# A change to a kernel

A Trainium2 kernel in raw Bass for eight cores. Each change is traced through the code before it is run; then its result is given, and at the end why.

## The inputs

From the reference program:

~~~python
D_MODEL = 1024
BATCH = 1
SEQ = 1024
DEPTH = 1
D_MIX = D_MODEL
D_ATTN = D_MIX // 2
D_CONV = D_MIX - D_ATTN
HEAD_DIM = 64
N_HEADS = D_ATTN // HEAD_DIM
CONV_GROUP = 64
N_CONV_GROUPS = D_CONV // CONV_GROUP
DILATED_CONFIGS = ((128, 1), (512, 4), (2048, 16))
BAND_BLOCK = 128
CONV_WIDTH = 3
FFN_CONV_WIDTH = 3
D_FF = 2816
EPS = 1e-6
kernel_name = "hybrid_dilated_attn_shortconv_convffn"
_drawn_inputs = setup_inputs
def setup_inputs(seed: int = 0) -> dict:
    key = jax.random.key(seed)
    ks = jax.random.split(key, 12)
    f32 = jnp.float32
    n = jax.random.normal
    d_in = 3 * D_ATTN + 3 * D_CONV
    return {
        "x": n(ks[0], (BATCH, SEQ, D_MODEL), f32),
        "norm1_g": 1.0 + 0.02 * n(ks[1], (DEPTH, D_MODEL), f32),
        "w_in": n(ks[2], (DEPTH, D_MODEL, d_in), f32) * D_MODEL ** -0.5,
        "mix_conv_w": n(ks[3], (DEPTH, CONV_WIDTH, D_CONV), f32) * CONV_WIDTH ** -0.5,
        "attn_out_g": 1.0 + 0.02 * n(ks[4], (DEPTH, D_ATTN), f32),
        "conv_out_g": 1.0 + 0.02 * n(ks[5], (DEPTH, D_CONV), f32),
        "w_out": n(ks[6], (DEPTH, D_MIX, D_MODEL), f32) * D_MIX ** -0.5,
        "norm2_g": 1.0 + 0.02 * n(ks[7], (DEPTH, D_MODEL), f32),
        "ffn_up": n(ks[8], (DEPTH, D_MODEL, 2 * D_FF), f32) * D_MODEL ** -0.5,
        "ffn_conv_w": n(ks[9], (DEPTH, FFN_CONV_WIDTH, 2 * D_FF), f32) * FFN_CONV_WIDTH ** -0.5,
        "ffn_down": n(ks[10], (DEPTH, D_FF, D_MODEL), f32) * D_FF ** -0.5,
        "final_norm_g": 1.0 + 0.02 * n(ks[11], (D_MODEL,), f32),
    }
def setup_inputs(seed=0):
    import zlib
    import numpy as np
    out = dict(_drawn_inputs(seed))
    spreads = {}
    factors = {'attn_out_g': 5.34, 'conv_out_g': 5.09, 'norm2_g': 5.042, 'final_norm_g': 2.83}
    for name, (base, spread) in spreads.items():
        noise = np.random.default_rng([zlib.crc32(name.encode()), seed]).standard_normal(out[name].shape)
        drawn = base * np.exp(spread * noise) if base else spread * noise
        out[name] = __import__('jax').numpy.asarray(drawn.astype(out[name].dtype))
    for name, factor in factors.items():
        out[name] = (out[name] * factor).astype(out[name].dtype)
    return out
~~~

## The kernel

This version passes the check below. Parts that the changes do not touch are left out, as marked.

~~~python
from contextlib import ExitStack
import concourse.bass as bass
from concourse import mybir
F32 = mybir.dt.float32
F32R = mybir.dt.float32r
ALU = mybir.AluOpType
ACT = mybir.ActivationFunctionType
P = 128
CORES = 8
EPS = 1e-6
MASKED = -1e30
HALO = 2
OWN = P + HALO
# ... lines 14 to 20 stand in the diff
GROUPS = 4
NEAR = 2 * P
LOT = P // GROUPS
SPAN = LOT + HALO
SPREAD = GROUPS * SPAN
T_HEAD = 2 * GROUPS * SPAN + 2 * SPREAD
OUT_EARLY = 6
# ... lines 28 to 33 left out
WARM_UP = 12
def key_order(S):
    far = S - NEAR
    return [GROUPS * m + g for g in range(GROUPS) for m in reversed(range(far // GROUPS))] + list(range(far, S))
def mixer_steps(NJ):
    steps = [("ss",), ("K", 0, 0), ("pick",), ("K", 0, 1), ("p", "q", 0), ("vs", 0)]
    for j in range(1, NJ):
# ... lines 41 to 47 stand in the diff
            steps.append(("vs", j))
        steps.append(("tp", b))
    steps.pop()
# ... lines 51 to 78 stand in the diff
def mlp_steps(NI):
    steps = []
    for i in range(1, NI):
        steps += [("up", i, "g"), ("up", i, "v")]
        if i >= DOWN_LAG:
            steps.append(("down", i - DOWN_LAG))
        if i == DOWN_LAG:
            steps.append(("residual",))
    steps += [("down", i) for i in range(NI - DOWN_LAG, NI - SIDED)]
    return steps + [("side", i, hf) for hf in range(2) for i in range(NI - SIDED, NI)]
# ... lines 89 to 92 left out
def ring_banks(uses):
    last = {}
    plan = {}
    for n, use in enumerate(uses):
        banks = (2, 3, 4, 5) if use[0] in ("K", "p", "cst") else range(6)
# ... lines 98 to 104 left out
def build_program(nc, head_d, xt, xo, wv, wk, wa, wb, wd, params_d, gf, bias_d, halo_bias_d, out):
    KT, _, S = xt.shape
    D = KT * P
    NT = S // P
    HALF = S // 2
    DA = wv.shape[2]
    NJ = DA // P
# ... lines 112 to 115 left out
    steps = mix_steps + proj_steps + ffn_steps
    uses = [use for use in map(ring_use, steps) if use]
    number = {use: n for n, use in enumerate(uses)}
    banks_of = ring_banks(uses)
    q_tiles = [use for use in uses if use[:2] == ("p", "q")]
    conv_tiles = [use for use in uses if use[0] == "p" and use not in q_tiles]
    a_tiles = q_tiles + conv_tiles[B_FREE:B_FREE + A_RING]
    b_tiles = conv_tiles[:B_FREE] + conv_tiles[B_FREE + A_RING:] + [use for use in uses if use[0] in ("out", "up")]
    a_order = {(what, j): n for n, (what, j) in enumerate((w, j) for w in "qcub" for j in range(NJ))}
    tps = [s for s in mix_steps if s[0] in ("tp", "tph")]
    tp_number = {s: n for n, s in enumerate(tps)}
# ... lines 127 to 133 stand in the diff
            return scope.enter_context(nc.sbuf_tensor(name, shape, dt))
        def sem(name):
            return ctx.enter_context(nc.semaphore(name))
        ident = sb("ident", [P, P])
        mean_all = sb("mean_all", [P, P])
        mean_group = sb("mean_group", [P, P])
        NPAR = KT + 5 * NJ + 3 * 2 * NI
        params = sb("params", [P, NPAR])
        g2 = params[:, 0:KT]
        attn_g = params[:, KT:KT + NJ]
# ... lines 144 to 149 left out
        eps = sb("eps", [P, 1])
# ... lines 151 to 155 left out
        mix = sb("mix", [P, KT, OWN])
        final_ss = sb("final_ss", [P, 4])
        V = sb("V", [P, NT, DA])
        with ExitStack() as mixer:
            with ExitStack() as values:
                with ExitStack() as rows:
                    x_raw = sb("x_raw", [P, X_RING, S], F32, rows)
                sum_parts = sb("sum_parts", [P, X_RING, S], F32R, values)
                x_sq = sb("x_sq", [P, 3, S], F32, values)
                wv_raw = sb("wv_raw", [P, WV_RING, DA], F32, values)
                wv_hi = sb("wv_hi", [P, WV_RING, DA], F32R, values)
# ... lines 167 to 176 stand in the diff
            p_sum = sb("p_sum", [P, HEADS + 1], F32, mixer)
            p_inv = sb("p_inv", [P, HEADS + 1], F32, mixer)
            marker = sb("marker", [P, 1], F32, mixer)
            a_ring = sb("a_ring", [P, A_RING, KT, P], F32, mixer)
            with ExitStack() as split:
                h_hi = sb("h_hi", [P, KT, S], F32R, split)
                h_lo = sb("h_lo", [P, KT, S], F32R, split)
# ... lines 184 to 191 stand in the diff
            y_sq = sb("y_sq", [P, 2, OWN], F32, mixer)
            y_r = sb("y_r", [P, OWN], F32, mixer)
            sb("wd_room", [P, WD_ROOM], F32, mixer)
            b_early = sb("b_early", [P, B_EARLY, KT, P], F32, mixer)
        b_late = sb("b_late", [P, B_LATE, KT, P])
        xm = sb("xm", [P, KT, OWN])
        h2 = sb("h2", [P, KT, OWN])
        with ExitStack() as sums:
            xm_sq = sb("xm_sq", [P, KT, OWN], F32, sums)
        h2_norm = sb("h2_norm", [P, KT, OWN])
# ... lines 202 to 215 left out
        scores = [ctx.enter_context(nc.psum_tensor(f"score{n}", [P, S], F32)) for n in range(2)]
        rest = [ctx.enter_context(nc.psum_tensor(f"bank{n}", [P, 512], F32)) for n in range(4, 8)]
        banks = [t[:, n * HALF:(n + 1) * HALF] for t in scores for n in range(2)] + [t[:, :] for t in rest]
        score = scores[0]
        turn = banks[6]
        pv_bank = banks[7]
# ... lines 222 to 236 left out
        v_by_act, v_by_dve, v_scaled = sem("v_by_act"), sem("v_by_dve"), sem("v_scaled")
# ... lines 238 to 240 left out
        ring_full, ring_drained = sem("ring_full"), sem("ring_drained")
        pads_cleared = sem("pads_cleared")
        score_full, logits_ready = sem("score_full"), sem("logits_ready")
        exps_ready, probs_ready = sem("exps_ready"), sem("probs_ready")
        halo_full, halo_logits, halo_exps, halo_probs = (sem(n) for n in ("halo_full", "halo_logits", "halo_exps", "halo_probs"))
        probT_zeroed = sem("probT_zeroed")
        turn_full, turn_drained = sem("turn_full"), sem("turn_drained")
        pv_full, o_squared, o_stat, o_r_ready, pv_drained = (
            sem(n) for n in ("pv_full", "o_squared", "o_stat", "o_r_ready", "pv_drained"))
# ... lines 250 to 261 left out
        def own(h):
            return slice(HD, P) if h % 2 else slice(0, HD)
        def group_rows(g):
            return slice(g * P // GROUPS, (g + 1) * P // GROUPS)
        def group_keys(g):
            return slice(g * FAR, (g + 1) * FAR)
        def far_place(g, start):
            start += g % 2 * (2 * P - FAR)
            return slice(start, start + FAR)
        def by_group(t):
            return t.rearrange("p (i g) -> p g i", g=GROUPS)
        def spread(t):
            return t.rearrange("p (g r) -> p g r", r=SPAN)[:, :, 0:LOT]
        HALO_COL = (GROUPS - 1) * SPAN - HALO
        T_NEAR = 2 * GROUPS * SPAN
        def turned(t):
            if t >= 2 * (GROUPS - 1):
                at = T_NEAR + (t - 2 * (GROUPS - 1)) * SPREAD
                return slice(at, at + SPREAD - HALO), slice(0, SPREAD - HALO)
            seen = {0: (0, LOT), 1: (0, SPAN + LOT), 2: (SPAN, SPAN + LOT), 3: (2 * SPAN, 3 * SPAN), 4: (2 * SPAN, 4 * SPAN - HALO),
# ... lines 282 to 287 stand in the diff
        def pieces(k):
            return k + 2
        sum_hi, sum_lo = (sum_parts[:, k % X_RING, :] for k in (KT - 3, KT - 2))
        def x_load(k, part):
            if k == 0:
                return (head_in, x_rest_in)[first_row.index(part)], 16
# ... lines 294 to 298 left out
        def _(sp):
# ... lines 300 to 313 left out
            def load_a(n):
                _, what, j = a_tiles[n]
                if n >= A_RING:
                    sp.wait_ge(ring_full, number[a_tiles[n - A_RING]] + 1)
                sp.dma_start(a_ring[:, n % A_RING], wa[a_order[what, j]]).then_inc(a_in[n % A_RING], 16)
            def load_b(n):
                if n >= B_RING:
                    sp.wait_ge(ring_full, number[b_tiles[n - B_RING]] + 1)
# ... lines 322 to 341 left out
            sp.wait_ge(v_full, NT)
            sp.wait_ge(ss_split, 1)
            sp.dma_start(bias[:], bias_d).then_inc(bias_in, 16)
            sp.dma_start(halo_prob[:], halo_bias_d).then_inc(halo_in, 16)
# ... lines 346 to 349 left out
            sp.wait_ge(ring_full, number["K", NJ - 1, 1] + 1)
# ... lines 351 to 353 left out
            sp.wait_ge(logits_ready, HEADS)
            for n in range(B_EARLY, B_RING + B_FREE):
                load_b(n)
            sp.wait_ge(ring_full, number[conv_tiles[-1]] + 1)
            sp.wait_ge(pv_full, NJ)
# ... lines 359 to 371 left out
        def _(pool):
            made = 0
            def const(ins):
                nonlocal made
                made += 1
                ins.then_inc(consts, 1)
# ... lines 378 to 388 left out
            pool.wait_ge(ring_full, number["K", 0, 0] + 1)
            for h in range(HEADS):
                pool.memset(probT[:, h, :], 0.0).then_inc(probT_zeroed, 1)
        @block.scalar
        def _(act):
            chain = 0
            def rsqrt(dst, src, done, bias):
                nonlocal chain
                chain += 1
                act.activation(dst, src, ACT.Ln, bias=bias).then_inc(act_chain, 1)
                act.wait_ge(act_chain, chain)
                act.activation(dst, dst, ACT.Exp, scale=-0.5).then_inc(done, 1)
            def split_wk(j):
                act.wait_ge(wk_in, 16 * (j + 1))
                if j >= WK_RING:
                    act.wait_ge(ring_full, number["K", j - WK_RING, 1] + 1)
                act.activation(wk_hi[:, j % WK_RING], wk_raw[:], ACT.Copy).then_inc(wk_hi_made, 1)
            def split_wd(i):
# ... lines 407 to 409 left out
                act.activation(wd_hi[:, i % WD_RING], wd_raw[:, i % WD_RING], ACT.Copy).then_inc(wd_hi_made, 1)
            act.dma_start(wv_raw[:, 0, :], wv[0]).then_inc(wv_in[0], 16)
            act.preload_act_table_set("natural_log_exp_and_others")
            for k in range(KT):
                n = k % WV_RING
                if k >= 1:
# ... lines 416 to 418 left out
                    act.activation(wv_hi[:, n, :], wv_raw[:, n, :], ACT.Copy).then_inc(wv_hi_made, 1)
                for part in (first_row if k == 0 else whole):
                    act.wait_ge(*x_load(k, part))
                    act.activation(h_hi[:, k, part], x_piece(k, part), ACT.Copy, scale=g1[:, k:k + 1]).then_inc(h_hi_made, 1)
                if k >= 3:
                    act.wait_ge(ss_summed, k - 2)
                for part in (first_row if k == 0 else whole):
                    act.activation(x_sq[:, 0 if k == 0 else 1 + k % 2, part], x_piece(k, part), ACT.Square).then_inc(x_squared, 1)
# ... lines 427 to 430 left out
            act.activation(sum_hi, x_sq[:, 0, :], ACT.Copy).then_inc(ss_hi_made, 1)
            for s in range(0, NT, 2):
                act.wait_ge(v_full, s + 1)
                act.activation(V[:, s, :], banks[s], ACT.Copy).then_inc(v_by_act, 1)
            def mlp_tile(s):
# ... lines 436 to 441 left out
                else:
                    act.wait_ge(a_made, i + 1)
                    act.activation(a_hi[:, i, :], a_full[:, i % 2, :], ACT.Copy).then_inc(a_hi_made, 1)
            for s in steps:
                use = ring_use(s)
                if s[0] == "ss":
                    act.wait_ge(consts, ALL_CONSTS)
                    act.wait_ge(ss_full, 1)
                    rsqrt(rstd[:, :], score[:, :], rstd_ready, eps[:, 0:1])
                elif s[0] == "K":
                    _, j, hf = s
                    if hf == 0 and j < NJ - 1:
                        split_wk(j + 1)
                elif s[0] == "exp":
                    h = s[1]
                    act.wait_ge(logits_ready, h + 1)
                    rows = prob[:, h % PROB_RING, :]
                    act.activation(rows, rows, ACT.Exp, bias=m_neg[:, h:h + 1],
# ... lines 460 to 476 stand in the diff
                    act.wait_ge(probT_zeroed, h + 1)
                    act.activation(probT[:, h, T_NEAR:T_HEAD].rearrange("p (t g r) -> p t g r", t=2, r=SPAN)[:, :, :, 0:LOT],
                                   turn[:, 0:NEAR].rearrange("p (t g i) -> p t g i", t=2, g=GROUPS), ACT.Copy)
                    act.activation(probT[:, h, 0:T_NEAR].rearrange("p (g c r) -> p c g r", c=2, r=SPAN)[:, :, :, 0:LOT],
                                   turn[:, NEAR:WIDTH].rearrange("p (c g i) -> p c g i", c=2, g=GROUPS),
# ... lines 482 to 495 stand in the diff
                    act.activation(y[:, j % 2, :], cu[:, 2:WIDE], ACT.Copy, scale=mix_w[:, 2, j:j + 1]).then_inc(y_started, 1)
                elif s[0] == "p" and s[1] == "b":
                    j = s[2]
                    act.wait_ge(ring_drained, number[s] + 1)
                    act.activation(y_sq[:, j % 2, :], y[:, j % 2, :], ACT.Square).then_inc(y_squared, 1)
                elif s[0] == "cst":
                    j = s[1]
                    act.wait_ge(ring_full, number[s] + 1)
                    if j >= 1:
                        act.wait_ge(ring_drained, number["cst", j - 1] + 1)
                    rsqrt(y_r[:, :], banks[banks_of[s][0]][:, 0:OWN], y_r_ready, eps[:, 0:1])
                elif use and use[0] == "out":
                    d = s[1]
                    act.wait_ge(ring_drained, number[use] + 1)
                    act.activation(h2[:, d, :], xm[:, d, :], ACT.Copy, scale=g2[:, d:d + 1]).then_inc(h2_ready, 1)
                    act.activation(xm_sq[:, d, :], xm[:, d, :], ACT.Square).then_inc(xm_squared, 1)
# ... lines 512 to 521 left out
            for hf in range(2):
                act.wait_ge(down_full, hf + 1)
                squares = (h2, h2_norm)[hf].rearrange("p k t -> p (k t)")[:, 0:HALF]
                act.activation(squares, down_banks[hf], ACT.Square, scale=float(D) ** -0.5,
                               accum_out=final_ss[:, hf:hf + 1]).then_inc(final_squared, 1)
# ... lines 527 to 531 left out
            act.activation(result[:, DVE_OUT:D], result[:, DVE_OUT:D], ACT.Copy, scale=final_ss[:, 3:4]).then_inc(second_ready, 1)
# ... lines 533 to 535 left out
        def _(dve):
            chain = 0
            def link(ins):
                nonlocal chain
                chain += 1
                ins.then_inc(dve_chain, 1)
                return chain
# ... lines 543 to 551 left out
            for k in range(KT):
# ... lines 553 to 561 left out
                for m, part in enumerate(first_row if k == 0 else whole):
                    dve.wait_ge(h_hi_made, m + 1 if k == 0 else pieces(k))
                    dve.scalar_tensor_tensor(out=h_lo[:, k, part], in0=x_piece(k, part), scalar=g1[:, k:k + 1],
                                             in1=h_hi[:, k, part].bitcast(F32), op0=ALU.mult, op1=ALU.subtract).then_inc(h_made, 1)
                if k >= 1:
# ... lines 567 to 569 left out
                    dve.tensor_tensor(x_sq[:, 0, :], x_sq[:, 0, :], x_sq[:, 1 + k % 2, :], ALU.add).then_inc(ss_summed, 1)
# ... lines 571 to 573 left out
            for s in range(1, NT, 2):
                dve.wait_ge(v_full, s + 1)
                dve.tensor_copy(V[:, s, :], banks[s]).then_inc(v_by_dve, 1)
            def mlp_tile(s):
# ... lines 578 to 580 left out
                dve.wait_ge(ring_full, number[use] + 1)
# ... lines 582 to 591 left out
                for tap in (1, 0):
                    dve.wait_ge(dve_chain, made)
                    ins = dve.scalar_tensor_tensor(out=zw, in0=p[:, tap:tap + P], scalar=ffn_w[:, tap, tile:tile + 1],
# ... lines 595 to 597 left out
                ins.then_inc(ring_drained, 1)
# ... lines 599 to 601 left out
                else:
                    dve.wait_ge(silu_done, i + 1)
                    dve.wait_ge(ring_drained, number[use] + 1)
                    dve.tensor_tensor(a_full[:, n, :], act_z[:, n, :], zw, ALU.mult).then_inc(a_made, 1)
                    if i >= SPLIT_LAG:
                        split_wd(i - SPLIT_LAG)
            def add_squares(d):
# ... lines 609 to 611 left out
                dve.tensor_tensor(xm_sq[:, 0, :], xm_sq[:, 0, :], xm_sq[:, d, :], ALU.add).then_inc(squares_summed, 1)
            def low_part(i):
                dve.wait_ge(a_hi_made, i + 1)
                dve.tensor_tensor(a_lo[:, i, :], a_full[:, i % 2, :], a_hi[:, i, :].bitcast(F32),
                                  ALU.subtract).then_inc(a_lo_made, 1)
            for s in steps:
                use = ring_use(s)
                p = banks[banks_of[use][0]] if use else None
                if use and use[0] != "up":
# ... lines 621 to 628 stand in the diff
                    for k in range(KT):
                        ins = dve.scalar_tensor_tensor(out=h_own[:, k, :], in0=x_own[:, k, :], scalar=g1[:, k:k + 1],
                                                       in1=rstd[:, WIDE0:S], op0=ALU.mult, op1=ALU.mult)
                    ins.then_inc(h_own_ready, 1)
                elif s[0] == "pick":
                    diagonal = mix.rearrange("p k t -> p (k t)")[:, 0:S].rearrange("p (t q) -> p t q", q=P)
                    picked = link(dve.tensor_tensor(diagonal, rstd[:, :].rearrange("p (t q) -> p t q", q=P),
                                                    ident[:, :].unsqueeze(1).broadcast_to([P, NT, P]), ALU.mult))
                    dve.wait_ge(dve_chain, picked)
                    read_off = link(dve.tensor_reduce(rstd_col[:, :], diagonal, mybir.AxisListType.X, ALU.add))
                elif s[0] == "vs":
                    if s[1] == 0:
                        dve.wait_ge(dve_chain, read_off)
                        dve.wait_ge(v_by_act, NT // 2)
                        dve.wait_ge(v_by_dve, NT // 2)
                    for t in range(s[1] * NT // (NJ - 1), (s[1] + 1) * NT // (NJ - 1)):
                        ins = dve.tensor_scalar(V[:, t, :], V[:, t, :], rstd_col[:, t:t + 1], None, ALU.mult)
                    ins.then_inc(v_scaled, 1)
                elif s[0] == "K":
                    _, j, hf = s
                    dve.tensor_tensor(half(keys[:, j, :], hf), p, half(rstd, hf), ALU.mult).then_inc(ring_drained, 1)
                    if hf == 0 and j < NJ - 1:
                        split_wk(j + 1)
                elif s[0] == "p":
                    _, what, j = s
                    if what == "q":
                        if j == 0:
                            dve.wait_ge(dve_chain, zeroed)
# ... lines 657 to 663 stand in the diff
                    elif what == "u":
                        dve.wait_ge(ring_drained, number["p", "c", j] + 1)
                        dve.tensor_tensor(cu[:, :], p[:, 0:WIDE], c_sb[:, :], ALU.mult).then_inc(ring_drained, 1)
                    else:
                        yj = y[:, j % 2, :]
                        dve.wait_ge(y_started, j + 1)
                        for tap in (1, 0):
                            n = link(dve.scalar_tensor_tensor(out=yj, in0=cu[:, tap:tap + OWN], scalar=mix_w[:, tap, j:j + 1],
                                                              in1=yj, op0=ALU.mult, op1=ALU.add))
                            dve.wait_ge(dve_chain, n)
                        dve.tensor_tensor(yj, p[:, 0:OWN], yj, ALU.mult).then_inc(ring_drained, 1)
                elif s[0] == "cst":
                    j = s[1]
                    dve.wait_ge(y_r_ready, j + 1)
                    dve.scalar_tensor_tensor(out=mix[:, NJ + j, :], in0=y[:, j % 2, :], scalar=conv_g[:, j:j + 1],
                                             in1=y_r[:, :], op0=ALU.mult, op1=ALU.mult).then_inc(ring_drained, 1)
                elif s[0] == "qk":
# ... lines 681 to 683 left out
                    dve.wait_ge(score_full, j + 1)
                    for h in (2 * j, 2 * j + 1):
                        if h >= PROB_RING:
                            dve.wait_ge(turn_full, tp_number["tp", h - PROB_RING] + 1)
                        dve.memset(marker[:, 0:1], 0.0)
                        done = link(dve.tensor_tensor_reduce(prob[:, h % PROB_RING, :], banks[h % 2], bias[:, h, :],
# ... lines 690 to 703 stand in the diff
                    dve.wait_ge(exps_ready, h + 1)
                    inverse = link(dve.reciprocal(p_inv[:, h:h + 1], p_sum[:, h:h + 1]))
                    dve.wait_ge(dve_chain, inverse)
                    rows = prob[:, h % PROB_RING, :]
# ... lines 708 to 725 stand in the diff
                    if d >= 2:
                        add_squares(d - 1)
                    if d == KT - 1:
                        add_squares(d)
                elif s[0] == "up" and s != ("up", 0, "g"):
                    if s == ("up", 0, "v"):
                        mlp_tile(("up", 0, "g"))
                    mlp_tile(s)
                    if s == ("up", 0, "v"):
                        for d in range(KT):
                            dve.tensor_tensor(h2_norm[:, d, :], h2[:, d, :], rstd2[:, :], ALU.mult).then_inc(h2_scaled, 1)
# ... lines 737 to 745 left out
            for hf in range(2):
                dve.wait_ge(final_squared, hf + 1)
                dve.tensor_tensor(half(result, hf), down_banks[hf], half(gf_row, hf), ALU.mult).then_inc(final_scaled, 1)
                if hf == 0:
                    dve.tensor_tensor(final_ss[:, 2:3], final_ss[:, 0:1], eps[:, 0:1], ALU.add).then_inc(final_first, 1)
            dve.wait_ge(final_scaled, 2)
            dve.wait_ge(final_rstd, 1)
            dve.tensor_scalar(result[:, 0:DVE_OUT], result[:, 0:DVE_OUT], final_ss[:, 3:4], None, ALU.mult).then_inc(result_ready, 1)
        @block.tensor
        def _(pe):
# ... lines 756 to 771 left out
            for k in range(KT - 1):
# ... lines 773 to 780 left out
                for t in tokens:
                    ins = pe.matmul(banks[t], h_lo[:, k, t * P:(t + 1) * P], wv_hi[:, n, :], start=False, stop=False)
                ins.then_inc(v_step, 1)
# ... lines 784 to 791 left out
            def free_ring(use):
                bank, before = banks_of[use]
                if before == "scores":
                    pe.wait_ge(logits_ready, HEADS)
# ... lines 796 to 800 left out
            def ring_tile(use, tile, rhs, ks, p, first, last):
                for k in ks:
                    if use[0] == "out" and k not in mixed:
                        if k >= NJ:
                            pe.wait_ge(ring_drained, number["cst", k - NJ] + 1)
                        else:
                            pe.wait_ge(pv_drained, k + 1)
# ... lines 808 to 812 left out
                    ins = pe.matmul(p, tile[:, k, :], rhs(k), start=first and k == ks[0], stop=last and k == ks[-1])
# ... lines 814 to 822 left out
            def out_tile(d, ks, first, last):
                use = ("out", d)
                p = free_ring(use) if first else banks[banks_of[use][0]]
                return ring_tile(use, weights(use), lambda k: mix[:, k, :], ks, p[:, 0:OWN], first, last)
            mixed = set()
            for s in steps:
                if s[0] == "ss":
# ... lines 830 to 832 left out
                    for hf in range(2):
                        pe.matmul(half(score, hf), mean_parts[:, :], half(sum_hi, hf), start=True, stop=False)
                        ins = pe.matmul(half(score, hf), mean_parts[:, :], half(sum_lo, hf), start=False, stop=True)
                    ins.then_inc(ss_full, 1)
                elif s[0] == "K":
# ... lines 838 to 841 left out
                    for k in range(KT):
                        ins = product(p, (wk_hi[:, n, k, :], wk_lo[:, n, k, :]),
                                      (half(h_hi[:, k, :], hf), half(h_lo[:, k, :], hf)), k == 0, k == KT - 1)
                    ins.then_inc(ring_full, 1)
                elif s[0] == "p":
                    p = free_ring(s)
                    pe.wait_ge(h_own_ready, 1)
                    tokens = slice(0 if s[1] in "cu" else HALO, WIDE)
                    ring_tile(s, weights(s), lambda k: h_own[:, k, tokens], range(KT), p[:, 0:WIDE - tokens.start],
                              True, True).then_inc(ring_full, 1)
                elif s[0] == "cst":
                    j = s[1]
                    p = free_ring(s)
                    pe.wait_ge(y_squared, j + 1)
                    pe.matmul(p[:, 0:OWN], mean_group[:, :], y_sq[:, j % 2, :], start=True, stop=True).then_inc(ring_full, 1)
# ... lines 857 to 888 stand in the diff
                    else:
# ... lines 890 to 901 stand in the diff
                    pe.wait_ge(turn_drained, max(tp_number[t] for t in (("tph",), ("tp", 2 * j), ("tp", 2 * j + 1))) + 1)
# ... lines 903 to 928 stand in the diff
                elif s[0] == "up":
                    _, i, what = s
                    p = free_ring(s)
                    ring_tile(s, weights(s), lambda k: (h2 if i < PLAIN else h2_norm)[:, k, :], range(KT),
                              p[:, 0:OWN], True, True).then_inc(ring_full, 1)
                elif s[0] == "down":
# ... lines 935 to 938 left out
                    if i == 0:
                        pe.wait_ge(turn_drained, len(tps))
                        pe.wait_ge(rstd2_ready, 1)
                    for hf in range(2):
                        ins = product(down_banks[hf], (a_hi[:, i, :], a_lo[:, i, :]), (half(wd_hi[:, n, :], hf), half(wd_lo[:, n, :], hf)),
                                      i == 0, False)
                    ins.then_inc(down_done, 1)
                elif s[0] == "side":
# ... lines 947 to 950 left out
                    ins = product(down_banks[hf], (a_hi[:, i, :], a_lo[:, i, :]), (half(wd_hi[:, n, :], hf), half(wd_lo[:, n, :], hf)),
                                  False, i == NI - 1)
                    if i == NI - 1:
                        ins.then_inc(down_full, 1)
                elif s[0] == "residual":
                    for d in range(KT):
                        at = d % 4 * P
                        pe.matmul(down_banks[d // 4][:, at:at + P], xm[:, d, HALO:OWN], ident[:, :], start=False, stop=False, is_transpose=True)
def position_tables(S, core, heads):
    import numpy as np
    key = P * (core + 1) - S + np.array(key_order(S))[None, :]
    far = (S - NEAR) // GROUPS
    def tables(query):
        dist = query - key
        seen = sum(((dist >= 0) & (dist <= window) & (dist % dilation == 0)).astype(np.int64)
                   for window, dilation in ((128, 1), (512, 4), (2048, 16)))
        seen = np.where((key < 0) & (query >= 0), 0, seen)
        logs = np.where(seen > 0, np.log(np.maximum(seen, 1)), MASKED)
        return np.stack([np.where(logs > MASKED, -2.0 ** -(h + 1) * dist + logs, MASKED) for h in range(heads)], 1)
    def reach(rows, places, width):
        found = np.full((*rows.shape[:-1], width), MASKED)
        for keys, at in places:
            found[..., at:at + keys.stop - keys.start] = rows[..., keys]
        left = np.ones(S, bool)
        for keys, _ in places:
            left[keys] = False
        assert rows[..., left].max() == MASKED
        return found
    group = [slice(g * far, (g + 1) * far) for g in range(GROUPS)]
# ... lines 980 to 991 stand in the diff
    import concourse.bacc as bacc
    from concourse.bass_utils import run_bass_kernel_spmd
    S, D = x.shape[1:]
    DA = attn_out_g.shape[1]
    F = ffn_down.shape[1]
    KT, NJ, NI = D // P, DA // P, F // P
    def by_column(w):
        return np.ascontiguousarray(w.reshape(KT, P, -1, P).transpose(2, 1, 0, 3))
# ... lines 1000 to 1016 left out
    for core in range(CORES):
        rows = padded[P * (core + 1):P * (core + 1) + S]
        turned = np.ascontiguousarray(rows.T[:, key_order(S)]).reshape(KT, P, S)
        bias, halo = position_tables(S, core, DA // HD)
# ... lines 1021 to 1031 left out
~~~

## The check

Each version is built for the chip and then run in the instruction-level simulator with its race detector on. The run must end, and the outputs must be finite and agree with the reference within bounds. A version can fail by a data race, a semaphore race, a deadlock, NaN or inf, wrong values, a read of memory that it has not written, or a refusal by the build. The simulator fills memory that was never written with NaN and refuses most reads of bytes that still belong to an earlier tile.

## Change 1, to the kernel above

~~~diff
--- before.py
+++ after.py
@@ -14,7 +14,7 @@
 WIDE = OWN + HALO
 HD = 64
 B_FREE = 6
-WD_ROOM = 11200
+WD_ROOM = 10900
 B_EARLY, B_LATE = 15, 6
 B_RING = B_EARLY + B_LATE
 X_RING, WV_RING, WK_RING, PROB_RING, A_RING, WD_RING = 3, 3, 2, 4, 4, 4
@@ -41,7 +41,7 @@
         a, b = 2 * j - 2, 2 * j - 1
         if j == NJ - 1:
             steps.append(("p", "q", j))
-        steps += [("K", j, 0), ("qk", j - 1), ("halo", j - 1), ("exp", a), ("exp", b), ("soft", a), ("soft", b), ("K", j, 1),
+        steps += [("K", j, 0), ("qk", j - 1), ("exp", a), ("exp", b), ("soft", a), ("soft", b), ("K", j, 1),
                   ("tp", a)]
         if j < NJ - 1:
             steps.append(("p", "q", j))
@@ -51,28 +51,14 @@
     a, b, j = 2 * NJ - 2, 2 * NJ - 1, NJ - 1
     conv = [("p", what, j) for j in range(NJ) for what in "cub"]
     fill = lambda: conv.pop(0)
-    steps += [fill(), ("qk", j), ("halo", j), ("tp", a - 1), ("exp", a), ("exp", b), fill(), ("soft", a), ("softh",), ("soft", b),
-              fill(), ("tp", a), fill(), ("tph",), ("cst", 0), fill(), ("tp", b)]
-    for j in range(NJ):
-        steps.append(("pv", j))
-        if conv:
-            steps.append(fill())
-        else:
-            steps.append(("outA", 2))
-        if conv:
-            steps.append(fill())
-        elif j == NJ - 2:
-            steps.append(("outA", 0))
-        steps.append(("as", j))
-        if j < NJ - 2:
-            steps += [fill(), ("cst", j + 1)]
-        elif j == NJ - 2:
-            steps += [("outA", 1), ("cst", j + 1)]
+    steps += [fill(), ("qk", j), ("halo",), ("tp", a - 1), ("exp", a), ("exp", b), fill(), ("soft", a), ("soft", b), ("softh",),
+              fill(), ("tp", a), fill(), ("tp", b), ("cst", 0), fill(), ("tph",), fill(), ("pv", 0), ("pv", 1), fill(), ("as", 0),
+              fill(), ("as", 1), ("cst", 1), fill(), fill(), ("cst", 2), fill(), fill(), ("pv", 2), ("pv", 3), ("outA", 0), ("as", 2),
+              ("outA", 1), ("cst", 3), ("outA", 2), ("as", 3)]
+    assert NJ == 4 and not conv
     return steps + [("outA", d) for d in range(3, OUT_EARLY)]
-def out_order(d, NJ, KT):
-    first = list(range(NJ, KT - 1)) + list(range(NJ - 2))
-    rest = [NJ - 2, KT - 1]
-    return (first, rest + [NJ - 1]) if d < 2 else (first + rest, [NJ - 1])
+def out_order(NJ, KT):
+    return list(range(NJ, KT - 1)) + list(range(NJ - 2)), [KT - 1] + list(range(NJ - 2, NJ))
 def out_steps(KT):
     steps = [("outB", d) for d in range(OUT_EARLY)]
     return steps + [("out", d) for d in range(OUT_EARLY, KT)] + [("up", 0, "g"), ("st2",), ("up", 0, "v")]
@@ -127,7 +113,8 @@
     HEADS = 2 * NJ
     FAR = (S - NEAR) // GROUPS
     WIDTH = NEAR + 2 * P
-    HALO_ROWS, HALO_WIDTH = HALO * LOT, 3 * P
+    HALO_KEY = S - P - HALF
+    HALO_TILES = range(HALO_KEY // P, HALO_KEY // P + HALF // P)
     ctx = ExitStack()
     with ctx:
         def sb(name, shape, dt=F32, scope=ctx):
@@ -167,10 +154,10 @@
                 wv_lo = sb("wv_lo", [P, WV_RING, DA], F32R, values)
             keys = sb("keys", [P, NJ, S], F32, mixer)
             queries = sb("queries", [P, NJ, P], F32, mixer)
-            q_halo = sb("q_halo", [P, NJ, HALO_ROWS], F32, mixer)
+            q_halo = sb("q_halo", [P, NJ, LOT], F32, mixer)
             bias = sb("bias", [P, HEADS, WIDTH], F32, mixer)
             probT = sb("probT", [P, HEADS, T_HEAD], F32, mixer)
-            halo_prob = sb("halo_prob", [HALO_ROWS, HALO_WIDTH], F32, mixer)
+            halo_prob = sb("halo_prob", [P, HALF], F32, mixer)
             prob = sb("prob", [P, PROB_RING, WIDTH], F32, mixer)
             m_raw = sb("m_raw", [P, HEADS + 1], F32, mixer)
             m_neg = sb("m_neg", [P, HEADS + 1], F32, mixer)
@@ -184,8 +171,8 @@
                 wk_raw = sb("wk_raw", [P, KT, P], F32, split)
                 wk_hi = sb("wk_hi", [P, WK_RING, KT, P], F32R, split)
                 wk_lo = sb("wk_lo", [P, WK_RING, KT, P], F32R, split)
-            o_sq = sb("o_sq", [P, SPREAD], F32, mixer)
-            o_r = sb("o_r", [P, SPREAD], F32, mixer)
+            o_sq = sb("o_sq", [P, 2, SPREAD], F32, mixer)
+            o_r = sb("o_r", [P, 2, SPREAD], F32, mixer)
             c_sb = sb("c_sb", [P, WIDE], F32, mixer)
             cu = sb("cu", [P, WIDE], F32, mixer)
             y = sb("y", [P, 2, OWN], F32, mixer)
@@ -282,6 +269,9 @@
                     5: (3 * SPAN - HALO, 4 * SPAN - HALO)}[t]
             at = {0: 0, 1: SPAN, 2: 3 * SPAN, 3: 4 * SPAN, 4: 5 * SPAN, 5: 7 * SPAN - HALO}[t]
             return slice(at, at + seen[1] - seen[0]), slice(*seen)
+        def values(j):
+            return pv_bank[:, j % 2 * SPREAD:(j % 2 + 1) * SPREAD]
+        o_mean = pv_bank[:, 2 * SPREAD:3 * SPREAD]
         def v_bank_free(eng, bank):
             eng.wait_ge(v_by_dve if bank % 2 else v_by_act, bank // 2 + 1)
         first_row, whole = [slice(0, FIRST), slice(FIRST, S)], [slice(0, S)]
@@ -460,17 +450,19 @@
                                    accum_out=p_sum[:, h:h + 1]).then_inc(exps_ready, 1)
                 elif s[0] == "softh":
                     act.wait_ge(halo_logits, 1)
-                    act.activation(halo_prob[:, :], halo_prob[:, :], ACT.Exp, bias=m_neg[0:HALO_ROWS, HEADS:HEADS + 1],
-                                   accum_out=p_sum[0:HALO_ROWS, HEADS:HEADS + 1]).then_inc(halo_exps, 1)
+                    act.activation(halo_prob[:, :], halo_prob[:, :], ACT.Exp, bias=m_neg[:, HEADS:HEADS + 1],
+                                   accum_out=p_sum[:, HEADS:HEADS + 1]).then_inc(halo_exps, 1)
                 elif s[0] == "tph":
                     act.wait_ge(turn_full, tp_number[s] + 1)
                     act.wait_ge(probT_zeroed, HEADS)
-                    by_query = turn[:, 0:3 * HALO_ROWS].rearrange("p (c a h) -> p h c a", c=3, a=HALO)[:, 0:HEADS]
-                    at = T_NEAR + HALO_COL
-                    act.activation(probT[:, :, at:at + HALO], by_query[:, :, 0, :], ACT.Copy)
-                    at = 4 * SPAN + LOT
-                    act.activation(probT[:, :, at:at + HALO * (SPAN + 1)].rearrange("p h (a r) -> p h r a", a=HALO)[:, :, 0:SPAN + 1:SPAN, :],
-                                   by_query[:, :, 1:3, :], ACT.Copy).then_inc(turn_drained, 1)
+                    by_head = turn[:, :].rearrange("p (c j r) -> p c j r", c=len(HALO_TILES), j=NJ)
+                    heads = probT[:, :, :].rearrange("p (j b) n -> p j b n", b=2)
+                    for c, tile in enumerate(HALO_TILES):
+                        held, seen = turned(tile)
+                        at = held.start + HALO_COL - seen.start
+                        ins = act.activation(heads[:, :, :, at:at + HALO],
+                                             by_head[:, c, :, 0:2 * HALO].rearrange("p j (b t) -> p j b t", b=2), ACT.Copy)
+                    ins.then_inc(turn_drained, 1)
                 elif s[0] == "tp":
                     h = s[1]
                     act.wait_ge(turn_full, tp_number[s] + 1)
@@ -482,14 +474,14 @@
                                    ACT.Copy).then_inc(turn_drained, 1)
                 elif s[0] == "pv":
                     j = s[1]
-                    act.wait_ge(pv_full, j + 1)
-                    act.activation(o_sq[:, :], pv_bank[:, 0:SPREAD], ACT.Square).then_inc(o_squared, 1)
+                    act.wait_ge(pv_full, j // 2 * 2 + 2)
+                    act.activation(o_sq[:, j % 2, :], values(j), ACT.Square).then_inc(o_squared, 1)
                 elif s[0] == "as":
                     j = s[1]
                     act.wait_ge(o_stat, j + 1)
-                    if j >= 1:
-                        act.wait_ge(pv_drained, j)
-                    rsqrt(o_r[:, :], pv_bank[:, 256:256 + SPREAD], o_r_ready, eps[:, 0:1])
+                    if j >= 2:
+                        act.wait_ge(pv_drained, j - 1)
+                    rsqrt(o_r[:, j % 2, :], o_mean, o_r_ready, eps[:, 0:1])
                 elif s[0] == "p" and s[1] == "u":
                     j = s[2]
                     act.wait_ge(ring_drained, number[s] + 1)
@@ -621,8 +613,6 @@
                     dve.wait_ge(ring_full, number[use] + 1)
                 if s[0] == "ss":
                     zeroed = link(dve.memset(q_halo[:], 0.0))
-                    dve.wait_ge(v_by_dve, NT // 2)
-                    dve.memset(pv_bank[0:HALO_ROWS, P:HALO_WIDTH], 0.0).then_inc(pads_cleared, 1)
                     dve.wait_ge(rstd_ready, 1)
                     dve.memset(score[:, :].rearrange("p (b n) -> p b n", b=2)[:, :, NEAR:WIDTH], 0.0).then_inc(pads_cleared, 1)
                     dve.wait_ge(own_in, 16)
@@ -657,7 +647,7 @@
                         dve.tensor_scalar(queries[:, j, :].rearrange("p (g i) -> p g i", g=GROUPS), by_group(p[:, HALO:OWN]),
                                           HD ** -0.5, None, ALU.mult)
                         for h in (2 * j, 2 * j + 1):
-                            ins = dve.tensor_scalar(q_halo[own(h), j, h:h + LOT + 1:LOT], p[own(h), 0:HALO], HD ** -0.5, None, ALU.mult)
+                            ins = dve.tensor_scalar(q_halo[own(h), j, h % 2 * HALO:(h % 2 + 1) * HALO], p[own(h), 0:HALO], HD ** -0.5, None, ALU.mult)
                         ins.then_inc(ring_drained, 1)
                     elif what == "c":
                         dve.tensor_copy(c_sb[:, :], p[:, 0:WIDE]).then_inc(ring_drained, 1)
@@ -690,14 +680,14 @@
                                                              1.0, -3e38, ALU.add, ALU.max, m_raw[:, h:h + 1]))
                         dve.wait_ge(dve_chain, done)
                         dve.tensor_scalar(m_neg[:, h:h + 1], m_raw[:, h:h + 1], -1.0, None, ALU.mult).then_inc(logits_ready, 1)
-                elif s == ("halo", NJ - 1):
+                elif s[0] == "halo":
                     dve.wait_ge(halo_in, 16)
                     dve.wait_ge(halo_full, 1)
                     dve.memset(marker[:, 0:1], 0.0)
-                    done = link(dve.tensor_tensor_reduce(halo_prob[:, :], pv_bank[0:HALO_ROWS, 0:HALO_WIDTH], halo_prob[:, :], 1.0, -3e38,
-                                                         ALU.add, ALU.max, m_raw[0:HALO_ROWS, HEADS:HEADS + 1]))
+                    done = link(dve.tensor_tensor_reduce(halo_prob[:, :], pv_bank, halo_prob[:, :], 1.0, -3e38,
+                                                         ALU.add, ALU.max, m_raw[:, HEADS:HEADS + 1]))
                     dve.wait_ge(dve_chain, done)
-                    dve.tensor_scalar(m_neg[0:HALO_ROWS, HEADS:HEADS + 1], m_raw[0:HALO_ROWS, HEADS:HEADS + 1], -1.0, None,
+                    dve.tensor_scalar(m_neg[:, HEADS:HEADS + 1], m_raw[:, HEADS:HEADS + 1], -1.0, None,
                                       ALU.mult).then_inc(halo_logits, 1)
                 elif s[0] == "soft":
                     h = s[1]
@@ -708,18 +698,18 @@
                     dve.tensor_scalar(rows, rows, p_inv[:, h:h + 1], None, ALU.mult).then_inc(probs_ready, 1)
                 elif s[0] == "softh":
                     dve.wait_ge(halo_exps, 1)
-                    inverse = link(dve.reciprocal(p_inv[0:HALO_ROWS, HEADS:HEADS + 1], p_sum[0:HALO_ROWS, HEADS:HEADS + 1]))
+                    inverse = link(dve.reciprocal(p_inv[:, HEADS:HEADS + 1], p_sum[:, HEADS:HEADS + 1]))
                     dve.wait_ge(dve_chain, inverse)
-                    dve.tensor_scalar(halo_prob[:, :], halo_prob[:, :], p_inv[0:HALO_ROWS, HEADS:HEADS + 1], None,
+                    dve.tensor_scalar(halo_prob[:, :], halo_prob[:, :], p_inv[:, HEADS:HEADS + 1], None,
                                       ALU.mult).then_inc(halo_probs, 1)
                 elif s[0] == "as":
                     j = s[1]
                     dve.wait_ge(o_r_ready, j + 1)
-                    dve.scalar_tensor_tensor(out=by_group(mix[:, j, HALO:OWN]), in0=spread(pv_bank[:, 0:SPREAD]),
-                                             scalar=attn_g[:, j:j + 1], in1=spread(o_r[:, :]), op0=ALU.mult, op1=ALU.mult)
+                    dve.scalar_tensor_tensor(out=by_group(mix[:, j, HALO:OWN]), in0=spread(values(j)),
+                                             scalar=attn_g[:, j:j + 1], in1=spread(o_r[:, j % 2, :]), op0=ALU.mult, op1=ALU.mult)
                     halo = slice(HALO_COL, HALO_COL + HALO)
-                    dve.scalar_tensor_tensor(out=mix[:, j, 0:HALO], in0=pv_bank[:, halo], scalar=attn_g[:, j:j + 1],
-                                             in1=o_r[:, halo], op0=ALU.mult, op1=ALU.mult).then_inc(pv_drained, 1)
+                    dve.scalar_tensor_tensor(out=mix[:, j, 0:HALO], in0=values(j)[:, halo], scalar=attn_g[:, j:j + 1],
+                                             in1=o_r[:, j % 2, halo], op0=ALU.mult, op1=ALU.mult).then_inc(pv_drained, 1)
                 elif use and use[0] == "out":
                     d = s[1]
                     dve.tensor_tensor(xm[:, d, :], p[:, 0:OWN], x_own[:, d, HALO:WIDE], ALU.add).then_inc(ring_drained, 1)
@@ -857,32 +847,22 @@
                 elif s[0] == "qk":
                     j = s[1]
                     if j == 0:
-                        pe.wait_ge(pads_cleared, 2)
+                        pe.wait_ge(pads_cleared, 1)
                     else:
                         pe.wait_ge(logits_ready, 2 * j)
                     pe.wait_ge(ring_drained, max(number["p", "q", j], number["K", j, 1]) + 1)
-                    for h in (2 * j, 2 * j + 1):
-                        pe.matmul(banks[h % 2][:, 0:NEAR], queries[own(h), j, :], keys[own(h), j, S - NEAR:S], start=True, stop=False)
-                    for g in range(GROUPS):
-                        rows = group_rows(g)
-                        for h in (2 * j, 2 * j + 1):
-                            ins = pe.matmul(banks[h % 2][rows, far_place(g, NEAR)], queries[own(h), j, rows], keys[own(h), j, group_keys(g)],
-                                            start=False, stop=True)
+                    for seen, place in ((lambda g: slice(S - NEAR, S), lambda g: slice(0, NEAR)), (group_keys, lambda g: far_place(g, NEAR))):
+                        for g in range(GROUPS):
+                            for h in (2 * j, 2 * j + 1):
+                                ins = pe.matmul(banks[h % 2][group_rows(g), place(g)], queries[own(h), j, group_rows(g)],
+                                                keys[own(h), j, seen(g)], start=seen is not group_keys, stop=seen is group_keys)
                     ins.then_inc(score_full, 1)
                 elif s[0] == "halo":
-                    j = s[1]
-                    for a in range(HALO):
-                        rows = slice(a * LOT, (a + 1) * LOT)
-                        pe.matmul(pv_bank[rows, 0:P], q_halo[:, j, rows], keys[:, j, S - NEAR:S - P], start=j == 0, stop=False)
-                    for a in range(HALO):
-                        rows = slice(a * LOT, (a + 1) * LOT)
-                        g = GROUPS - HALO + a
-                        reach = slice(g * FAR, (g + 1) * FAR + (a == 0))
-                        at = far_place(g, P).start
-                        ins = pe.matmul(pv_bank[rows, at:at + reach.stop - reach.start], q_halo[:, j, rows], keys[:, j, reach],
-                                        start=False, stop=j == NJ - 1)
-                    if j == NJ - 1:
-                        ins.then_inc(halo_full, 1)
+                    v_bank_free(pe, 7)
+                    for j in range(NJ):
+                        ins = pe.matmul(pv_bank[group_rows(j), :], q_halo[:, j, :], keys[:, j, HALO_KEY:HALO_KEY + HALF],
+                                        start=True, stop=True)
+                    ins.then_inc(halo_full, 1)
                 elif s[0] in ("tp", "tph"):
                     if tp_number[s] == 0:
                         v_bank_free(pe, 6)
@@ -890,12 +870,12 @@
                         pe.wait_ge(turn_drained, tp_number[s])
                     if s[0] == "tph":
                         pe.wait_ge(halo_probs, 1)
-                        rows, R, chunks = halo_prob, HALO_ROWS, HALO_WIDTH // P
+                        rows, chunks = halo_prob, len(HALO_TILES)
                     else:
                         pe.wait_ge(probs_ready, s[1] + 1)
-                        rows, R, chunks = prob[:, s[1] % PROB_RING, :], P, WIDTH // P
+                        rows, chunks = prob[:, s[1] % PROB_RING, :], WIDTH // P
                     for c in range(chunks):
-                        ins = pe.transpose(turn[:, c * R:(c + 1) * R], rows[:, c * P:(c + 1) * P], ident[0:R, 0:R])
+                        ins = pe.transpose(turn[:, c * P:(c + 1) * P], rows[:, c * P:(c + 1) * P], ident[:, :])
                     ins.then_inc(turn_full, 1)
                 elif s[0] == "pv":
                     j = s[1]
@@ -903,26 +883,28 @@
                     if j == 0:
                         pe.wait_ge(v_scaled, NJ - 1)
                         pe.wait_ge(halo_logits, 1)
-                    else:
+                    elif j % 2 == 0:
                         pe.wait_ge(pv_drained, j)
                     order = [NT - 2, NT - 1, *range(NT - 2)]
                     for t in order:
                         held, seen = turned(t)
                         for h in (2 * j, 2 * j + 1):
-                            ins = pe.matmul(pv_bank[own(h), seen], V[:, t, h * HD:(h + 1) * HD], probT[:, h, held],
+                            ins = pe.matmul(values(j)[own(h), seen], V[:, t, h * HD:(h + 1) * HD], probT[:, h, held],
                                             start=t == order[0], stop=t == order[-1])
                     ins.then_inc(pv_full, 1)
                 elif s[0] == "as":
                     j = s[1]
                     pe.wait_ge(o_squared, j + 1)
-                    pe.matmul(pv_bank[:, 256:256 + SPREAD], mean_group[:, :], o_sq[:, :], start=True, stop=True).then_inc(o_stat, 1)
+                    if j >= 1:
+                        pe.wait_ge(pv_drained, j)
+                    pe.matmul(o_mean, mean_group[:, :], o_sq[:, j % 2, :], start=True, stop=True).then_inc(o_stat, 1)
                 elif s[0] == "outA":
-                    out_tile(s[1], out_order(s[1], NJ, KT)[0], True, False)
+                    out_tile(s[1], out_order(NJ, KT)[0], True, False)
                 elif s[0] == "outB":
                     pe.wait_ge(pv_drained, NJ)
-                    out_tile(s[1], out_order(s[1], NJ, KT)[1], False, True).then_inc(ring_full, 1)
+                    out_tile(s[1], out_order(NJ, KT)[1], False, True).then_inc(ring_full, 1)
                 elif s[0] == "out":
-                    out_tile(s[1], sum(out_order(s[1], NJ, KT), []), True, True).then_inc(ring_full, 1)
+                    out_tile(s[1], sum(out_order(NJ, KT), []), True, True).then_inc(ring_full, 1)
                 elif s[0] == "st2":
                     pe.wait_ge(squares_summed, KT - 1)
                     pe.matmul(pv_bank[:, 0:OWN], mean_all[:, :], xm_sq[:, 0, :], start=True, stop=True).then_inc(st2_full, 1)
@@ -980,12 +962,10 @@
     own = tables(P * core + np.arange(P)[:, None]).reshape(LOT, GROUPS, heads, S).transpose(1, 0, 2, 3)
     bias = [reach(own[g], [(slice(S - NEAR, S), 0), (group[g], NEAR + g % 2 * (2 * P - far))], NEAR + 2 * P) for g in range(GROUPS)]
     rows = tables(P * core - HALO + np.arange(HALO)[:, None])
-    halo = np.zeros((HALO, LOT, 3 * P))
-    for a, extra in ((0, 1), (1, 0)):
-        g = GROUPS - HALO + a
-        keys = slice(group[g].start, group[g].stop + extra)
-        halo[a, :heads] = reach(rows[a], [(slice(S - NEAR, S - P), 0), (keys, P + g % 2 * (2 * P - far))], 3 * P)
-    return np.concatenate(bias).astype(np.float32), halo.reshape(HALO * LOT, -1).astype(np.float32)
+    at = slice(S - P - S // 2, S - P)
+    halo = np.zeros((heads // 2, LOT, S // 2))
+    halo[:, :2 * HALO] = reach(rows, [(at, 0)], S // 2).reshape(HALO, heads // 2, 2, -1).transpose(1, 2, 0, 3).reshape(heads // 2, 2 * HALO, -1)
+    return np.concatenate(bias).astype(np.float32), halo.reshape(P, -1).astype(np.float32)
 def kernel(x, norm1_g, w_in, mix_conv_w, attn_out_g, conv_out_g, w_out, norm2_g, ffn_up, ffn_conv_w, ffn_down,
            final_norm_g):
     import numpy as np
~~~

### Trace

1. Hunks in order.
   - `WD_ROOM` goes from 11200 to 10900.
   - `mixer_steps` has one `halo` step, the order tp 6, tp 7, `tph`, and paired `pv` steps.
   - `out_order` no longer depends on d.
   - `HALO_KEY`, `HALO_TILES` are new; `q_halo`, `halo_prob`, `o_sq`, `o_r` change shape.
   - `values(j)` and `o_mean` name columns of `pv_bank` (bank 7).
   - ACT: `softh`, `tph`, `pv`, `as`. DVE: the pad memset goes; `q_halo` columns, `halo`, `softh`, `as` change.
   - PE: `pads_cleared`, `qk`, `halo`, transposes, `pv`, `as`, out tiles.
   - Host: halo bias layout.

2. Numbers: S=1024, NJ=4, HEADS=8, FAR=192, SPAN=34, SPREAD=136, HALO_KEY=384, HALO_TILES=3..6, HALO_COL=100, T_NEAR=272.

3. Do the 512 halo keys suffice? Queries -2 and -1 fall in groups 2 and 3. Far keys of those groups are 384..767, and near keys before the own block are 768..895. The dilation-1 keys -129 and -130 are the first keys of groups 3 and 2. All lie in 384..895, so `reach` keeps its assert. Host row is j*32 + b*2 + a; the device column is `h % 2 * HALO` + a in block j. They agree. Pad rows have zero bias and zero queries, so their softmax is uniform and finite.

4. Are the halo matmuls legal and ordered? Each writes 32 partitions at 32j, 512 fp32, one bank, `start=True`; the Trainium skill gives the zero region as bank × written quadrants, so four j do not disturb each other. `v_bank_free(pe, 7)` waits `v_by_dve` >= 4, after `V[:, 7]` is copied out. `q_halo` and `keys` of all j are covered by the `ring_drained` wait of qk 3 just before. DVE reads after `halo_full`; `pv` 0 waits `halo_logits`. Closed.

5. Does `tph` land in the right columns? Tile 3: 136+100-68=168. Tile 4: 170+32=202. Tile 5: 236. Tile 6: 272+100=372. `tp` writes 32 of each 34 columns: 136-167, 170-201, 204-235, 238-269, so 168, 202, 236 are pads, and 372 lies after 340-371. Shapes are [128,4,2,2] on both sides. `tph` is now number 8, so each `pv` waits `turn_drained` 9. Closed.

6. Is `qk` still right? Each group's near matmul starts its own quadrant, then the far one overwrites columns with clear bits. Pad columns keep the zeros of the score memset, and `pads_cleared` 1 is that memset. The other old increment is gone with its memset. Closed.

7. Fills: c0; u0; b0; c1; (cst 0) u1; (tph) b1; (pv) c2; (as 0) u2; (cst 1) b2, c3; (cst 2) u3, b3. That is 12, so `not conv` holds. cst 1, 2, 3 follow b1, b2, b3. `y[j % 2]` at u2 follows cst 0, at u3 cst 1. Deadlock? ACT at pv 0 waits `pv_full` 2; PE's pv 1 waits on nothing from pv 0. pv 2 waits `pv_drained` 2, from as 1, earlier on all engines. outA 0 needs cst 0-2 and `pv_drained` 2. No cycle in the printed lines.

8. Are columns 134, 135, 270, 271 written before `Square` reads all 136? No `pv` tile reaches them, but the halo matmul wrote all 512 columns of bank 7, so they hold finite logits. Closed.

9. Space: q_halo -512 B, halo_prob +512, o_sq and o_r +1088, WD_ROOM -1200: net -112 B, so the printed pool shrinks. `b_early` begins lower, and `y_r` ends 1088 B higher. Whether the left-out late tensors clear both is decided by lines not printed.

10. Reuse of `o_sq` and `o_r`: as j>=2 waits `pv_drained` j-1, which covers DVE's read of `o_r[j-2]`. pv 2 is behind as 0 and as 1. `o_mean` for as 1 waits `pv_drained` 1, behind ACT's read of it. Closed by bytes.

11. Now bank 7 by bank. ACT waits `pv_full, j // 2 * 2 + 2` so that it reads only once both `pv` are finished; as j>=1 waits `pv_drained` j, so PE does not write `o_mean` while DVE reads `values(j-1)`. Which line keeps PE's as 0 apart from ACT's second square? PE: `pe.wait_ge(o_squared, j + 1)`, i.e. 1; the `pv_drained` wait is skipped for j=0. ACT: square of `values(0)` raises `o_squared` to 1, then the square of `values(1)` reads columns 136-271 of bank 7 on all partitions. PE's as 0 writes columns 272-407 of the same bank, all quadrants.

12. Does something else order them? Between pv 1 and as 0 PE issues only c2. Its bank was last used by an earlier ring tile drained by DVE, and none of its printed waits follow ACT's pv 1. ACT's rsqrt comes later and waits for as 0, so it is no help. The pair is unordered. The Trainium skill says any two engines on one bank × quadrant collide, whatever columns they touch. As 2 repeats this: it waits `o_squared` 3 and `pv_drained` 2 while ACT's square for pv 3 may run; only outA 0 lies between.

13. By time, c2's eight fp32 products probably outlast ACT's two 136-column squares, so an actual overlap may not occur; the order is still not enforced by any semaphore.

14. Forecast: values, halo layout and step order hold. The found fault is the unordered bank 7 pair of as 0 against the square of `values(1)` (and as 2 against `values(3)`). A detector working from ordering by bank reports it; one working from actual overlap may not. The unprinted late layout is the second doubt.

Verdict before the run: it fails with a data race (chance of passing: 46 in 100).

### Result

The version failed with a data race.

~~~text
PsumBankConflict: PSUM bank conflict (core 0): PE WRITE(bank7) and the earlier Activation READ(bank7) both use PSUM bank 7, partitions 0-31, and nothing orders them: the earlier instruction is Activation instruction #74 and engine PE is only synchronized with Activation instructions through #73.
Prior Instruction I-438 : ACT Activation wait:S[pv_full]>=2 out=[dt.float32@o_sq_set+136:[[272, 128], [1, 136]]] in=[dt.float32@bank7_set+136:[[512, 128], [1, 136]], 0, 1, 0] func=ActivationFunctionType.Square  update:S[o_squared]++1
Current Instruction I-2192 :  PE Matmult wait:S[o_squared]>=1 out=[dt.float32@bank7_set+272:[[512, 128], [1, 136]]] in=[dt.float32@o_sq_set:[[272, 128], [1, 136]], dt.float32@mean_group_set:[[128, 128], [1, 128]]] start_tensor_calc=True stop_tensor_calc=True tile_size=(128, 128) tile_position=(0, 0)  update:S[o_stat]++1
~~~

## Trying a fix

Steps 11 and 12 found this. PE's `as` 0 writes bank 7 from column 272 after `o_squared` >= 1, Activation #73, while #74 squares `values(1)` at column 136. The wait must count both squares of the pair, which also orders `as` 2 behind the square of `values(3)`.

~~~diff
--- before.py
+++ after.py
@@ -895,5 +895,5 @@
                 elif s[0] == "as":
                     j = s[1]
-                    pe.wait_ge(o_squared, j + 1)
+                    pe.wait_ge(o_squared, j // 2 * 2 + 2)
                     if j >= 1:
                         pe.wait_ge(pv_drained, j)
~~~

The counts become 2, 2, 4, 4. Both squares of a pair precede `as` of its first tile in every engine's order and wait only on `pv_full`, so no cycle arises. Later statistics also wait for `pv_drained`, which covers the reads of DVE and the preceding rsqrt. No space changes. The remaining risk is a second fault after this point: `o_sq` and `o_r` grew, and late tensors over them stand in lines left out. Chance of passing: 68 in 100.

The patched version passed the check.

The pass confirms that the pair in the message is now ordered and that no second fault follows in the simulator; the patched version was not run on a chip. The patch cures the fault: PE waits for counts 2, 2, 4, 4. It gives up only the freedom of `as` 0 and `as` 2 to run beside the second square of their pair, and keeps the paired `pv` steps. The forecast's late tensors "over them" were a guess at left-out lines.

## Why change 1 failed

The deciding rule is the one that the Trainium skill gives on PSUM and that the message applies: two engines may not touch one bank and quadrant at the same time, whatever the columns.

On a chip an overlap would raise `PSUM_COLLISION` and may corrupt what ACT reads. Whether the two overlap in time is not run.

Before the change one `pv` preceded each `as`, so a count of j + 1 covered the latest square.

The trace in hindsight. The verdict was right, by the real cause. Steps 11 and 12 decided it, naming the exact pair; the same gap at `as` 2 is real and closed by the same repair line. Step 13's timing is a guess that no run shows; the message settles that the detector works from ordering. Step 9's doubt about the late tensors rested on left-out lines; the patched version keeps that layout and passes, which settles it for the check.

To carry over. When a change packs two results into the same quadrants of one PSUM bank and issues their producers together, check that the next matmul which writes those quadrants is ordered after every earlier access to them by another engine, not only after the instruction that made its own operand.
